# A change to a kernel

A Trainium2 kernel in raw Bass. Each change is traced through the code before it is run; then its result is given, and at the end why.

## The inputs

From the reference program:

~~~python
D_MODEL = 1024
BATCH = 1
SEQ = 512
DEPTH = 2
N_MIXERS = 2
PLE_DIM = 256
ATT_HEADS = 16
ATT_HEAD_DIM = 64
ATT_WIDTH = ATT_HEADS * ATT_HEAD_DIM
QUERY_BLOCK = 128
REC_HEADS = 8
REC_KEY_DIM = 128
REC_VAL_DIM = 128
REC_WIDTH = REC_HEADS * REC_KEY_DIM
REC_VWIDTH = REC_HEADS * REC_VAL_DIM
CHUNK = 64
N_ATT_LAYERS = (DEPTH + 1) // 2
N_REC_LAYERS = DEPTH // 2
EPS = 1e-6
DEPTH_2 = 1
HEAD_DIM = 64
N_HEADS_A = 8
N_HEADS_B = 8
WIDTH_A = N_HEADS_A * HEAD_DIM
WIDTH_B = N_HEADS_B * HEAD_DIM
ROPE_DIM = HEAD_DIM // 4
ROPE_THETA = 500000.0
IDX_HEADS = 8
IDX_DIM = 64
TOPK_MAX = 256
BLOCK_Q = 128
D_FF = 4 * D_MODEL
IN_SPLITS = (WIDTH_A, WIDTH_A, WIDTH_A,
             WIDTH_B, WIDTH_B, WIDTH_B,
             IDX_HEADS * IDX_DIM, IDX_DIM,
             IDX_HEADS,
             D_MODEL, D_MODEL)
IN_COLS = sum(IN_SPLITS)
_drawn_inputs = setup_inputs
def setup_inputs(seed=0):
    out = dict(first_inputs(seed))
    for name, value in second_inputs(seed + 1).items():
        if name != "x":
            out[name + "_2"] = value
    return out
def setup_inputs(seed=0):
    import zlib
    import numpy as np
    out = dict(_drawn_inputs(seed))
    spreads = {}
    factors = {'b_ada_2': 4.807, 'g_post_mix_2': 3.677, 'g_pre_ffn_2': 3.712, 'g_post_ffn_2': 3.82}
    for name, (base, spread) in spreads.items():
        noise = np.random.default_rng([zlib.crc32(name.encode()), seed]).standard_normal(out[name].shape)
        drawn = base * np.exp(spread * noise) if base else spread * noise
        out[name] = __import__('jax').numpy.asarray(drawn.astype(out[name].dtype))
    for name, factor in factors.items():
        out[name] = (out[name] * factor).astype(out[name].dtype)
    return out
~~~

## The kernel

This version passes the check below. Parts that the changes do not touch are left out, as marked.

~~~python
from contextlib import ExitStack
import numpy as np
import concourse.bass as bass
from concourse import mybir
P = 128
T = 512
TT = T // P
D = 1024
KT = D // P
G = 512
HD = 64
NEG = -3.0e38
# ... lines 13 to 18 stand in the diff
F32R = mybir.dt.float32r
I32 = mybir.dt.int32
ALU = mybir.AluOpType
ACT = mybir.ActivationFunctionType
AX = mybir.AxisListType
STAGES = [
    ("norm0", 8, 0, 8, 8), ("qkv0", 24, 12, 0, 0), ("g0", 0, 8, 0, 0), ("at0", 8, 0, 8, 8),
    ("outa0", 4, 2, 0, 0), ("pt0", 2, 0, 2, 2), ("outb0", 4, 2, 0, 0), ("pj0", 8, 2, 0, 0), ("ht0", 8, 0, 8, 8),
    ("pg0", 8, 4, 8, 0),
    ("norm1", 8, 0, 8, 8), ("qfi1", 24, 12, 8, 0), ("g1", 0, 8, 0, 0), ("at1", 8, 0, 8, 8),
# ... lines 29 to 35 stand in the diff
for _name, *_use in STAGES:
    BASE[_name] = tuple(_at)
    _at = [a + b for a, b in zip(_at, _use)]
CHUNKS = _at[1]
class Chain:
# ... lines 41 to 47 left out
    def after(self, ins):
        self.mark(ins)
        self.wait()
    def enter(self, i, per):
        self.start, self.per, self.turn = self.n, per, i * per
# ... lines 53 to 55 left out
def build(nc, a):
    ctx = ExitStack()
    with ctx:
# ... lines 59 to 63 left out
        slot = {x: sb(f"slot_{x}", [P, 4096]) for x in "ABC"}
        d_at = nc.sbuf_base
        slot["D"] = sb("slot_D", [P, 4096])
        feat = {x: slot[x][:, :].rearrange("p (k t) -> p k t", k=KT) for x in "ABCD"}
        tok = {x: slot[x][:, :].rearrange("p (t d) -> p t d", t=TT) for x in "ABCD"}
        xh, xl = sb("xh", [P, KT, T], F32R), sb("xl", [P, KT, T], F32R)
        y_at = nc.sbuf_base
        yh = sb("yh", [P, KT, T], F32R)
        yl_at = nc.sbuf_base
        yl = sb("yl", [P, KT, T], F32R)
# ... lines 74 to 78 left out
        ev = sb("ev", [P, 4, T])
# ... lines 80 to 94 left out
        rope_t = slot["D"][:, 3200:3264].rearrange("p (a t f) -> p a t f", a=2, t=TT)
        wsm = slot["D"][:, 0:576].rearrange("p (k n) -> p k n", k=KT)
        wsm_h = nc.alloc_sbuf_tensor_at("w_small_hi", [P, KT, 72], F32R, offset=d_at + 4 * 576)
        wsm_l = nc.alloc_sbuf_tensor_at("w_small_lo", [P, KT, 72], F32R, offset=d_at + 4 * 1152)
        ada_w = [wk[:, 0:4, :], wk[:, 4:8, :], wl[:, 0:4, :]]
# ... lines 100 to 109 stand in the diff
        r_tree = wl[:, 0:4, :].rearrange("p a (b c) -> p (a b) c", b=2)
        r_f2 = [ev[:, 3, 0:256], ev[:, 3, 256:512]]
        r_kt = [wl[:, 4 + e, 0:384] for e in range(2)]
# ... lines 113 to 120 left out
        SB, TB, OB = (0, 1, 5), (2, 3), (4, 6)
        ps = ctx.enter_context(nc.psum_tensor("banks", [P, 8, 512], F32))
        w_landed = [sem(f"w_landed{s}") for s in range(2)]
        w_split, w_ready, w_free = sem("w_split"), sem("w_ready"), sem("w_free")
        bank_full, bank_free = sem("bank_full"), sem("bank_free")
        ev_free, hi_done = sem("ev_free"), sem("hi_done")
        const_in, late_in = sem("const_in"), sem("late_in")
        dve_self, act_self = sem("dve_self"), sem("act_self")
        stored = sem("stored")
        apart = sem("apart")
        S = {}
        def sg(name):
            if name not in S:
                S[name] = sem(name)
            return S[name]
        def cols(w, c0, n=G, k0=0, kn=4):
            return w[k0 * P:(k0 + kn) * P, c0:c0 + n].rearrange("(k p) n -> p k n", p=P)
        win0, wout0 = a["att_w_in"][0], a["att_w_out"][0]
        win1, wout1 = a["rec_w_in"][0], a["rec_w_out"][0]
        win2, wout2 = a["w_in_2"][0], a["w_out_2"][0]
# ... lines 141 to 146 left out
        def _(sp):
# ... lines 148 to 161 left out
            ):
                sp.dma_start(dst, src).then_inc(const_in, 16)
            sp.dma_start(h[:, :, :], a["x"][0].rearrange("(t p) d -> p t d", p=P)).then_inc(sg("x_in"), 16)
            count = [0]
            def load(src, kn=4, n=G):
                c = count[0]
                sp.wait_ge(w_ready, c + 1)
                sp.dma_start(raw[c % 2][:, 0:kn, 0:n], src).then_inc(w_landed[c % 2], 16)
                count[0] += 1
            for c in range(24):
                if c >= 3:
                    sp.wait_ge(sg("ada_used"), c - 2)
                sp.dma_start(ada_w[c % 3], cols(wada, c // 2 * G, k0=4 * (c % 2))).then_inc(sg(f"ada_landed{c % 3}"), 16)
# ... lines 175 to 177 left out
            def load_groups(w, n, c0=0):
                if n < 4:
                    for g in range(n):
                        load(cols(w, c0 + g * G))
                        load(cols(w, c0 + g * G, k0=4))
                    return
                first = count[0]
                with sp.Fori(0, n) as g:
                    for half in range(2):
                        sp.wait_ge(w_ready, 2 * g + (first + half + 1))
                        src = w[half * 4 * P:(half + 1) * 4 * P, bass.ds(g * G + c0, G)]
                        sp.dma_start(raw[half][:, :, :], src.rearrange("(k p) n -> p k n", p=P))\
                          .then_inc(w_landed[half], 16)
                count[0] += 2 * n
            def load_beside(w, c0):
                for t in range(4):
                    for half in range(2):
                        load(cols(w, c0 + t * 256, 256, k0=4 * half), n=256)
# ... lines 196 to 202 left out
            load_groups(win1, 6)
            load_beside(win1, 3 * D)
            load_groups(wout1, 2)
            load_ple(1)
# ... lines 207 to 217 stand in the diff
                    load(cols(wff1, i * G))
                    load(cols(wff1, i * G, k0=4))
                if i > 0:
                    load(cols(wff2, 0, k0=4 * (i - 1)))
                    load(cols(wff2, G, k0=4 * (i - 1)))
# ... lines 223 to 227 left out
        def _(pool):
# ... lines 229 to 232 left out
            with pool.Fori(0, CHUNKS // 2) as i:
                for s in range(2):
                    pool.wait_ge(w_landed[s], 16 * i + 16)
                    pool.wait_ge(w_free, 2 * i + (s + 1))
                    pool.tensor_tensor(wh[s][:, :, :], raw[s][:, :, :], nothing, ALU.add).then_inc(w_split, 1)
# ... lines 238 to 241 left out
        def _(pe):
# ... lines 243 to 256 left out
            def group(n, c, feature_major, act_h=xh, act_l=xl, a0=0, chunks=2, kn=4, static=0, ready=None):
                n8, c2 = static
                for ch in range(chunks):
                    pe.wait_ge(w_ready, c + (ch + 3))
                    for m in range(4):
                        if ch == 0:
                            pe.wait_ge(bank_free, n + (m + 1))
                        for k in range(kn):
                            if ready and m == 0:
                                pe.wait_ge(ready[0], ready[1] + 4 * ch + k + 1)
                            mm = three(ps[:, (n8 + m) % 8, :], (c2 + ch) % 2, k, act_h, act_l, a0 + 4 * ch + k, m,
                                       feature_major, ch == 0 and k == 0, ch == chunks - 1 and k == kn - 1)
                        if ch == chunks - 1:
                            mm.then_inc(bank_full, 1)
                            if m == 3:
                                pe.drain().then_inc(w_free, 1)
                        elif m == 3:
                            mm.then_inc(w_free, 1)
            def groups(name, count, kinds, skip=0, **kw):
                n0, c0 = BASE[name][0] + 4 * skip, BASE[name][1] + 2 * skip
                static = (n0 % 8, c0 % 2)
                if count >= 4:
                    with pe.Fori(0, count // 2) as i:
                        for half in range(2):
                            group(8 * i + (n0 + 4 * half), 4 * i + (c0 + 2 * half), kinds,
                                  static=((n0 + 4 * half) % 8, c0 % 2), **kw)
# ... lines 283 to 285 left out
            def transposes(name, src, ready, tiles=KT, skip=0):
                n0 = BASE[name][0]
                pe.wait_ge(*ready)
                for k in range(tiles):
                    n = n0 + k
                    pe.wait_ge(bank_free, n + 1)
                    for t in range(TT):
                        tr = pe.transpose(bank(n)[:, t * P:t * P + P], src[:, t, k * P:k * P + P], ident[:, :])
# ... lines 294 to 315 stand in the diff
                            b, p, r, q = t, t // 8, t // 4 % 2, t % 4
                            hs, kw = slice(HD * r, HD * r + HD), (q + 1) * P
                            if b % 8 == 0:
                                pe.wait_ge(sg(x + "_staged"), 2 * i + (p + 1))
                            if b >= 3:
                                pe.wait_ge(sg(x + "_max"), 16 * i + (b - 2))
                            mm = pe.matmul(ps[:, SB[b % 3], 0:kw], a_q[p][hs, q * P:q * P + P], a_k[p][hs, 0:kw],
                                           start=True, stop=not bias)
                            if bias:
# ... lines 325 to 332 stand in the diff
                            if b >= 2:
                                pe.wait_ge(sg(x + "_evac"), 16 * i + (b - 1))
                            for j in range(b % 4 + 1):
                                mm = pe.transpose(ps[:, TB[b % 2], j * P:j * P + P], a_s[b % 3][:, j * P:j * P + P],
                                                  ident[:, :])
                            mm.then_inc(sg(x + "_turned"), 1)
                        if t >= 3:
                            b = t - 3
                            p, r, q = b // 8, b // 4 % 2, b % 4
                            pe.wait_ge(sg(x + "_evac"), 16 * i + (b + 1))
                            if b >= 2:
                                pe.wait_ge(sg(x + "_out"), 16 * i + (b - 1))
                            for j in range(q + 1):
                                mm = pe.matmul(ps[:, OB[b % 2], 0:HD], a_p[b % 3][:, j * P:j * P + P],
# ... lines 347 to 354 stand in the diff
            groups("qkv0", 2, False, skip=4)
            all_banks_free("at0")
            pe.wait_ge(sg("ada_acc"), 12)
            for n in range(12):
                for c in range(4):
                    mm = pe.matmul(ps[:, 7, 4 * n + c:4 * n + c + 1], ada_acc[n][:, c * P:c * P + P],
                                   one[:, :], start=True, stop=True)
            mm.then_inc(sg("ada_sum"), 1)
            pe.wait_ge(sg("fl_split"), 1)
            for t in range(TT):
                for k in range(KT):
# ... lines 366 to 368 left out
                    mm = pe.matmul(ps[:, 0, 16 * t:16 * t + 16], xl[:, k, cut], wsm_h[:, k, 0:16], start=False, stop=k == KT - 1)
            mm.then_inc(sg("fl_full"), 1)
            pe.wait_ge(sg("fl_rows"), 1)
# ... lines 372 to 378 stand in the diff
                transposes(f"pt{l}", tok_p, (sg(f"p_in{l}"), 16), tiles=2)
                groups(f"outb{l}", 1, False, act_h=yh, act_l=yl)
                n0, c0, _, _ = BASE[f"pj{l}"]
                pe.wait_ge(ev_free, BASE[f"pt{l}"][2] + 6)
# ... lines 383 to 392 left out
            with pe.Fori(0, 4) as i:
                for s in range(8):
                    for e in range(2):
# ... lines 396 to 400 left out
                        for j in range(TT):
                            cut = slice(j * P, j * P + P)
                            mm = pe.matmul(ps[:, e, cut], r_k[e][:, cut], r_q[e][:, cut], start=True, stop=True)
                        mm.then_inc(sg("lev_used"), 1)
# ... lines 405 to 407 left out
                for e in range(2):
# ... lines 409 to 411 left out
                    mm.then_inc(sg("kd_turned"), 1)
                for e in range(2):
# ... lines 414 to 417 left out
                    mm.then_inc(sg("state_add"), 1)
                for e in range(2):
# ... lines 420 to 426 left out
                    mm.then_inc(sg("rec_full"), 1)
# ... lines 428 to 431 left out
            def rope_group(n, c, u, static, **kw):
                group(n, c, True, static=static, **kw)
                for m in range(4):
                    pe.wait_ge(bank_free, n + (m + 9))
# ... lines 436 to 443 left out
            n0, c0, _, _ = BASE["va2"]
# ... lines 445 to 447 left out
            for t in range(TT):
                for k in range(KT):
# ... lines 450 to 453 left out
                    mm = pe.matmul(o, xl[:, k, cut], wsm_h[:, k, :], start=False, stop=k == KT - 1)
            mm.then_inc(sg("ki_full"), 1)
            pe.wait_ge(sg("ki_rows"), 1)
            for t in range(TT):
                mm = pe.transpose(ps[:, 1, t * P:t * P + P], ev[:, 1, t * P:t * P + P], ident[:, :])
            mm.then_inc(sg("ki_turned"), 1)
            pe.wait_ge(sg("ki_ready"), 1)
            for q in range(TT):
                kw = (q + 1) * P
                for hh in range(8):
                    b = 8 * q + hh
                    hs = slice(HD * (hh % 2), HD * (hh % 2) + HD)
                    if b >= 2:
                        pe.wait_ge(sg("idx_relu"), b - 1)
                    pe.matmul(ps[:, 2 + b % 2, 0:kw], feat["A"][hs, hh // 2, q * P:q * P + P], ev[hs, 2, 0:kw],
                              start=True, stop=True).then_inc(sg("idx_full"), 1)
            pe.wait_ge(sg("idx_relu"), 32)
            n0, c0, _, _ = BASE["b2"]
# ... lines 472 to 509 stand in the diff
                for b in range(2):
                    pe.wait_ge(bank_free, n0 + b + 1)
                    for k in range(4):
                        c = modc[:, col + 4 * b + k:col + 4 * b + k + 1]
                        mm = pe.matmul(bank(n0 + b)[:, k * P:k * P + P], c.broadcast_to([P, P]), ident[:, :],
                                       start=True, stop=True)
                    mm.then_inc(bank_full, 1)
            rows_of("ga2_0", 16)
            transposes("norm3", tok["D"], (sg("norm3_xn"), TT))
            n0, c0, u0, _ = BASE["ffn"]
            def ff1(n, c, st):
                group(n, c, True, static=st, ready=split_of("norm3"))
            def ff2(n, c, u, st, half):
                pe.wait_ge(ev_free, u)
                for g in range(2):
                    group(n + 4 * g, c + g, False, act_h=yh, act_l=yl, a0=4 * half, chunks=1,
                          static=((st[0] + 4 * g) % 8, (st[1] + g) % 2))
# ... lines 527 to 541 left out
        def _(act):
            A = Chain(act, act_self)
            act.sem_inc(bank_free, 8)
            def empty(n, dst, func=ACT.Copy, **kw):
                act.wait_ge(bank_full, n + 1)
                act.activation(dst, ps[:, n % 8, :], func, **kw).then_inc(bank_free, 1)
            def empty_to_ev(n, u, func=ACT.Copy, **kw):
                act.wait_ge(ev_free, u + 1)
                empty(n, ev[:, u % 4, :], func, **kw)
# ... lines 551 to 557 left out
            def turned_with_gain(name, gains, bias=None, tiles=KT):
                n0, _, u0, _ = BASE[name]
                for k in range(tiles):
                    if gains is None:
                        empty_to_ev(n0 + k, u0 + k)
                    else:
                        empty_to_ev(n0 + k, u0 + k, ACT.Identity, scale=gains[:, k:k + 1],
                                    bias=0.0 if bias is None else bias[:, k:k + 1])
# ... lines 566 to 568 left out
            def gated(name, **gain):
                n0, _, u0, _ = BASE[name]
                for m in range(8):
                    act.activation(feat["A"][:, m, :], feat["A"][:, m, :], ACT.Silu).then_inc(sg(name + "_silu"), 1)
# ... lines 573 to 579 left out
            def out_and_ple(l):
# ... lines 581 to 588 left out
                n0, _, u0, _ = BASE[f"pg{l}"]
                for m in range(8):
                    empty_to_ev(n0 + m, u0 + m, ACT.Sigmoid)
                    if m > 4:
# ... lines 593 to 607 stand in the diff
                            act.wait_ge(sg(x + "_max"), 16 * i + (b + 1))
                            act.activation(a_s[b % 3][:, 0:kw], a_s[b % 3][:, 0:kw], ACT.Exp, scale=-1.0,
                                           bias=nmax[:, b % 8:b % 8 + 1], accum_out=esum[:, b % 8:b % 8 + 1])\
                               .then_inc(sg(x + "_exp"), 1)
                        if t >= 2:
                            b = t - 2
                            kw = (b % 4 + 1) * P
                            act.wait_ge(sg(x + "_turned"), 16 * i + (b + 1))
                            if b >= 3:
# ... lines 617 to 624 stand in the diff
            for t in range(TT):
                square("norm0", t, h, tok["B"], sg("x_in"), 16)
            root("norm0")
            turned_with_gain("norm0", gcol[:, 0, :])
            act.dma_start(wsm[:, :, 0:16], cols(win0, 4 * D, 16, kn=KT)).then_inc(sg("fl_in"), 16)
            empty_all("qkv0", 8, lambda m: feat["A"][:, m, :], scale=HD ** -0.5)
            empty_all("qkv0", 8, lambda m: feat["B"][:, m, :], skip=8)
            empty_all("qkv0", 8, token_dst("C"), skip=16)
            act.wait_ge(sg("fl_x"), 1)
            A.after(act.activation(feat["D"][:, 5, :], feat["D"][:, 7, :], ACT.Abs))
            act.activation(feat["D"][:, 5, :], feat["D"][:, 5, :], ACT.Exp, scale=-1.0).then_inc(act_self, 1)
            A.n += 1
# ... lines 637 to 643 stand in the diff
            out_and_ple(0)
            turned_with_gain("norm1", gcol[:, 1, :])
            empty_all("qfi1", 8, lambda m: feat["A"][:, m, :])
# ... lines 647 to 650 left out
            act.wait_ge(bank_free, BASE["at1"][0] + 8)
            act.wait_ge(sg("f_ready"), KT)
            act.dma_start(ev[:, 0:2, :], a["c_levels"].rearrange("p (a s) -> p a s", a=2)).then_inc(sg("level_in"), 16)
            with act.Fori(0, 4) as i:
                for e in range(2):
                    act.wait_ge(sg("rec_full"), 2 * i + (e + 1))
                    act.sem_inc(apart, 1)
                    act.activation(r_q[e], feat["A"][:, 2 * i + e, :], ACT.Copy)
# ... lines 659 to 666 stand in the diff
                for e in range(2):
                    act.wait_ge(sg("rec_full"), 2 * i + (e + 3))
                    for j in range(TT):
                        act.sem_inc(apart, 1)
                        act.activation(r_junk[:, (4 * e + j) % 2 * P:(4 * e + j) % 2 * P + P], ps[:, 3 + e, j * P:j * P + P],
                                       ACT.Square, accum_out=stat2[:, bass.ds(i * 8 + 4 * e + j, 1)]).then_inc(sg("junk"), 1)
                        act.wait_ge(sg("junk"), 8 * i + (4 * e + j + 1))
                    act.sem_inc(apart, 1)
                    act.activation(tok["D"][:, :, bass.ds(i * 2 * P + e * P, P)],
                                   ps[:, 3 + e, :].rearrange("p (t d) -> p t d", t=TT), ACT.Copy).then_inc(sg("rec_out"), 1)
# ... lines 677 to 685 left out
            act.dma_start(slot["D"][:, 3200:3264], a["c_rope_t"]).then_inc(sg("rope_in"), 16)
            act.dma_start(wsm, cols(win2, 7 * G, 72, kn=KT)).then_inc(sg("ki_in"), 16)
# ... lines 688 to 692 left out
            n0, _, u0, _ = BASE["qi2"]
            rope_group(n0, u0, lambda m: feat["A"][:, m, :], 1.0)
            n0, _, u0, _ = BASE["qka2"]
# ... lines 696 to 706 left out
                       .then_inc(sg("idx_relu"), 1)
            empty_all("b2", 4, lambda m: feat["D"][:, m, :], scale=HD ** -0.5)
# ... lines 709 to 740 stand in the diff
            act.dma_start(grow[:, :], a["g_post_mix_2"][0].partition_broadcast(P)).then_inc(sg("grow2"), 16)
            empty_all("out2", 4, token_dst("B"))
            emptied_with_squares(2, BASE["out2"][0] + 4)
# ... lines 744 to 749 left out
            n0, _, u0, _ = BASE["ffn"]
# ... lines 751 to 768 left out
        def _(dve):
            V = Chain(dve, dve_self)
            dve.sem_inc(ev_free, 4)
            X = (xh, xl)
            Y = (yh, yl)
            def split(n, u, s, dst, k):
                dve.wait_ge(bank_free, n + 9)
                split_tile(ev[:, u % 4, :], s, dst, k).then_inc(ev_free, 1)
            def split_tile(src, s, dst, k):
                dve.tensor_copy(dst[0][:, k, :], src).then_inc(hi_done, 1)
                dve.wait_ge(hi_done, s + 1)
                return dve.tensor_tensor(dst[1][:, k, :], src, dst[0][:, k, :].bitcast(F32), ALU.subtract)
# ... lines 781 to 784 left out
            def rstd(name):
                dve.wait_ge(sg(name + "_ss"), TT)
                dve.tensor_scalar(stat[:, 4:8], stat[:, 0:4], 1.0 / D, EPS, ALU.mult, ALU.add).then_inc(sg(name + "_var"), 1)
# ... lines 788 to 792 left out
                    dve.tensor_scalar(tok["D"][:, t, :], h[:, t, :], stat[:, 12 + t:13 + t], None, ALU.mult)\
                       .then_inc(sg(name + "_xn"), 1)
            def post(l, last=None):
                rstd(f"post{l}")
                dve.wait_ge(sg(f"grow{l}"), 16)
                if l >= 2:
                    dve.wait_ge(bank_free, BASE[f"ga2_{l - 2}"][0] + 10)
                    V.after(dve.tensor_tensor(grow[:, :], grow[:, :], slot["C"][:, 0:D], ALU.mult))
# ... lines 801 to 811 left out
                    V.after(dve.tensor_tensor(e, e, feat["A"][:, m, :], ALU.mult))
# ... lines 813 to 824 left out
                    V.after(dve.tensor_tensor(e, e, tok["A"][:, t, n * G:n * G + G], ALU.mult))
# ... lines 826 to 828 left out
            def attention(x, pairs, src, strip, bias):
                per_turn = 16
                with dve.Fori(0, pairs // 2) as i:
                    V.enter(i, per_turn)
                    def stage(p):
                        if p == 0:
                            dve.sem_inc(apart, 1)
                        dve.tensor_copy(a_q[p], src[0][:, 2 * i + p, :])
                        dve.tensor_copy(a_k[p], src[1][:, 2 * i + p, :])
                        if bias:
                            for r in range(2):
                                dve.tensor_scalar(bias_q[2 * p + r][:, :], feat["D"][:, 7, :],
                                                  sel[:, bass.ds(4 * i + (2 * p + r), 1)], None, ALU.mult)
                        dve.tensor_copy(a_v[p], src[2][:, :, bass.ds(i * 2 * P + p * P, P)]).then_inc(sg(x + "_staged"), 1)
                    stage(0)
                    for t in range(20):
                        if t < 16:
                            b = t
                            kw = (b % 4 + 1) * P
                            dve.wait_ge(sg(x + "_scores"), 16 * i + (b + 1))
                            if b >= 3:
                                dve.wait_ge(sg(x + "_turned"), 16 * i + (b - 2))
                            dve.sem_inc(apart, 1)
                            dve.tensor_tensor_reduce(a_s[b % 3][:, 0:kw], ps[:, SB[b % 3], 0:kw], strip(b % 4), -1.0,
                                                     -NEG, ALU.add, ALU.min, nmax[:, b % 8:b % 8 + 1])\
                               .then_inc(sg(x + "_max"), 1)
                        if t == 3:
                            stage(1)
                        if t >= 4:
                            b = t - 4
                            q, o = b % 4, b % 8
                            dve.wait_ge(sg(x + "_exp"), 16 * i + (b + 1))
                            V.after(dve.reciprocal(rsum[:, o:o + 1], esum[:, o:o + 1]))
                            dve.wait_ge(sg(x + "_summed"), 16 * i + (b + 1))
                            dve.tensor_scalar(tok["C"][:, q, bass.ds(i * 2 * P + b // 4 * HD, HD)], ps[:, OB[b % 2], 0:HD],
                                              rsum[:, o:o + 1], None, ALU.mult).then_inc(sg(x + "_out"), 1)
                V.leave(pairs // 2)
# ... lines 866 to 941 left out
                V.mark(dve.tensor_scalar(feat["B"][:, m, :], e, lbc[:, 0, m:m + 1], lbc[:, 1, m:m + 1], ALU.mult, ALU.add))
                V.after(dve.tensor_scalar(feat["C"][:, m, :], e, lbc[:, 5, m:m + 1], lbc[:, 0, m:m + 1], ALU.mult, ALU.add))
# ... lines 944 to 961 left out
                        V.after(dve.tensor_tensor(r_q[e], r_q[e], feat["B"][:, 2 * i + e, :], ALU.mult))
# ... lines 963 to 1022 left out
            def rope_group(n, u, dst):
                for m in range(4):
# ... lines 1025 to 1030 left out
                    dve.sem_inc(ev_free, 1)
# ... lines 1032 to 1073 left out
            for q in range(1, TT):
# ... lines 1075 to 1087 left out
                V.after(dve.tensor_tensor(w, w, e, ALU.add))
                V.after(dve.tensor_scalar(strip, w, 1.0, -NEG, ALU.subtract, ALU.mult))
            dve.wait_ge(bank_free, BASE["at2"][0] + 8)
            attention("top", 4, (feat["B"], feat["B"][:, 4:8, :], tok["C"]), lambda q: isc[:, KOFF[q]:KOFF[q] + (q + 1) * P],
# ... lines 1092 to 1140 stand in the diff
            split_all("norm3", X)
            n0, _, u0, s0 = BASE["ffn"]
            n, u, s = n0, u0, s0
            for i in range(9):
                if i < 8:
                    for m in range(4):
                        dve.wait_ge(bank_free, n + m + 9)
                        e = ev[:, (u + m) % 4, :]
                        V.after(dve.tensor_tensor(e, e, e, ALU.mult))
                        split_tile(e, s + m, Y, 4 * (i % 2) + m).then_inc(ev_free, 1)
                    n, u, s = n + 4, u + 4, s + 4
                if i > 0:
                    for m in range(8):
                        dve.wait_ge(bank_free, n + m + 9)
# ... lines 1155 to 1160 left out
                        dve.sem_inc(ev_free, 1)
                    n, u = n + 8, u + 8
            post(3, last=sg("final"))
def constants():
# ... lines 1165 to 1171 left out
    levels = np.zeros((P, 8, P), np.float32)
    for l in range(1, 8):
# ... lines 1174 to 1180 stand in the diff
    ang = pos[:, None] * freq[None, :].astype(np.float32)
    cos, sin = np.cos(ang).astype(np.float32), np.sin(ang).astype(np.float32)
    fcos, fsin, perm = np.ones((P, T), np.float32), np.zeros((P, T), np.float32), np.zeros((P, P), np.float32)
# ... lines 1184 to 1208 left out
~~~

## The check

Each version is built for the chip and then run in the instruction-level simulator with its race detector on. The run must end, and the outputs must be finite and agree with the reference within bounds. A version can fail by a data race, a semaphore race, a deadlock, NaN or inf, wrong values, a read of memory that it has not written, or a refusal by the build. The simulator fills memory that was never written with NaN and refuses most reads of bytes that still belong to an earlier tile.

## Change 1, to the kernel above

~~~diff
--- before.py
+++ after.py
@@ -13,6 +13,10 @@
 EPS = 1e-6
 TOPK = min(256, T // 4)
 ISCALE = (64 ** -0.5) * (8 ** -0.5)
+STK_UNIT = [(0, 0), (1, 0), (2, 0), (2, 256)]
+STK_COLS = [512, 384, 384]
+GATE_A = [0, 1, 4, 5, 2, 3, 6, 7]
+GATE_B = [0, 4, 1, 5, 2, 6, 3, 7]
 TREE = {4: 0, 8: 128, 16: 192, 32: 224, 64: 240, 128: 248}
 KOFF = [0, 128, 384, 768]
 F32 = mybir.dt.float32
@@ -29,7 +33,7 @@
     ("outa1", 4, 2, 0, 0), ("pt1", 2, 0, 2, 2), ("outb1", 4, 2, 0, 0), ("pj1", 8, 2, 0, 0), ("ht1", 8, 0, 8, 8),
     ("pg1", 8, 4, 8, 0),
     ("norm2", 8, 0, 8, 8), ("qi2", 8, 2, 4, 0), ("qka2", 16, 4, 8, 0), ("va2", 4, 2, 0, 0),
-    ("b2", 12, 6, 0, 0), ("at2", 4, 0, 4, 4), ("merge2", 32, 12, 16, 8), ("out2", 8, 4, 0, 0), ("ga2_0", 2, 0, 0, 0),
+    ("b2", 12, 6, 0, 0), ("ga2", 0, 4, 0, 0), ("at2", 4, 0, 4, 4), ("gb2", 0, 8, 0, 0), ("merge2", 16, 4, 16, 8), ("out2", 8, 4, 0, 0), ("ga2_0", 2, 0, 0, 0),
     ("norm3", 8, 0, 8, 8), ("ffn", 96, 32, 96, 32), ("ga2_1", 2, 0, 0, 0),
 ]
 BASE, _at = {}, [0, 0, 0, 0]
@@ -100,10 +104,9 @@
         ada_acc = [wl[:, j, :] for j in range(4, 8)] + [ev[:, j, :] for j in range(4)] + [feat["D"][:, j, :] for j in range(4, 8)]
         tok_p = slot["C"][:, 0:1024].rearrange("p (t d) -> p t d", t=TT)
         tri, ones, strict, strict_neg = (grow[:, j * P:j * P + P] for j in range(4))
-        z_t = slot["A"][:, 0:2048].rearrange("p (j t) -> p j t", j=TT)
-        sp_t = slot["A"][:, 2048:4096].rearrange("p (j t) -> p j t", j=TT)
-        at_t = slot["B"][:, 0:2048].rearrange("p (j t) -> p j t", j=TT)
-        ln_t = slot["B"][:, 2048:4096].rearrange("p (j t) -> p j t", j=TT)
+        stk_sp = [[feat["A"][:, 3 * e + u, :] for u in range(3)] for e in range(2)]
+        stk_at = [[feat["A"][:, 6, :], feat["A"][:, 7, :], slot["C"][:, 0:G]],
+                  [slot["C"][:, j * D:j * D + G] for j in (1, 2, 3)]]
         isc = slot["A"][:, 2048:3328]
         level = ev[:, 0:2, :].rearrange("p a (l s) -> p (a l) s", l=4).bitcast(I32)
         r_q, r_k, r_sc, r_in = ([wk[:, 2 * j + e, :] for e in range(2)] for j in range(4))
@@ -207,11 +210,11 @@
             load_groups(win2, 1, 6 * G)
             load_groups(win2, 3)
             load_groups(win2, 3, 3 * G)
+            load_groups(win2, 2, 3656)
+            load_beside(win2, 4680)
             for n in range(2):
-                for gate, up in ((3656, a["w_up_a_2"][0]), (4680, a["w_up_b_2"][0])):
-                    load(cols(win2, gate + n * G))
-                    load(cols(win2, gate + n * G, k0=4))
-                    load(cols(up, n * G))
+                load(cols(a["w_up_a_2"][0], n * G))
+                load(cols(a["w_up_b_2"][0], n * G))
             load_groups(wout2, 2)
             for i in range(9):
                 if i < 8:
@@ -294,22 +297,22 @@
                     tr.then_inc(bank_full, 1)
             def split_of(name):
                 return ev_free, BASE[name][2] + 4
-            def beside(x, i, unit):
+            def beside(x, i, unit, tiles=2):
                 (m, k), c0 = divmod(unit, 8), BASE[x][1]
                 if k == 0:
-                    pe.wait_ge(sg(x + "_free"), 2 * i + (m + 1))
+                    pe.wait_ge(sg(x + "_free"), tiles * i + (m + 1))
                 if m == 0 and k % 4 == 0:
                     pe.wait_ge(w_ready, 2 * i + (c0 + k // 4 + 3))
                 mm = three(ps[:, 7, :], k // 4, k % 4, xh, xl, k, m, True, k == 0, k == 7)
                 if k == 7:
                     mm.then_inc(sg(x + "_full"), 1)
-                    if m == 1:
+                    if m == tiles - 1:
                         pe.drain().then_inc(w_free, 1)
-                elif m == 1 and k == 3:
+                elif m == tiles - 1 and k == 3:
                     mm.then_inc(w_free, 1)
             def all_banks_free(name):
                 pe.wait_ge(bank_free, BASE[name][0] + 8)
-            def attention(x, pairs, bias, side=None):
+            def attention(x, pairs, bias, side, tiles):
                 with pe.Fori(0, pairs // 2) as i:
                     for t in range(19):
                         if t < 16:
@@ -325,8 +328,11 @@
                                 mm = pe.matmul(ps[:, SB[b % 3], 0:kw], bias_q[2 * p + r][:, q * P:q * P + P],
                                                bias_k[:, 0:kw], start=False, stop=True)
                             mm.then_inc(sg(x + "_scores"), 1)
-                        if side and t < 17 and t != 8:
+                        if tiles == 2 and t < 17 and t != 8:
                             beside(side, i, t - (t > 8))
+                        if tiles == 4 and t < 16:
+                            beside(side, i, 2 * t, 4)
+                            beside(side, i, 2 * t + 1, 4)
                         if 2 <= t < 18:
                             b = t - 2
                             pe.wait_ge(sg(x + "_exp"), 16 * i + (b + 1))
@@ -347,8 +353,7 @@
                                                a_v[p][:, j, HD * r:HD * r + HD], start=j == 0, stop=j == q)
                             mm.then_inc(sg(x + "_summed"), 1)
                 pe.wait_ge(sg(x + "_out"), 8 * pairs)
-                if side:
-                    pe.wait_ge(sg(side + "_free"), pairs + 1)
+                pe.wait_ge(sg(side + "_free"), tiles * pairs // 2 + 1)
             pe.wait_ge(const_in, 16 * CONSTS)
             transposes("norm0", tok["D"], (sg("norm0_xn"), TT))
             groups("qkv0", 4, True, ready=split_of("norm0"))
@@ -372,7 +377,7 @@
             for t in range(TT):
                 mm = pe.transpose(ps[:, 1, t * P:t * P + P], ev[:, 0, t * P:t * P + P], ident[:, :])
             mm.then_inc(sg("fl_turned"), 1)
-            attention("fox", 8, True, "g0")
+            attention("fox", 8, True, "g0", 2)
             transposes("at0", tok["C"], (sg("fox_out"), 64))
             def out_and_ple(l):
                 groups(f"outa{l}", 1, False, act_h=yh, act_l=yl, ready=split_of(f"at{l}"))
@@ -472,38 +477,54 @@
             for g in range(3):
                 group(n0 + 4 * g, c0 + 2 * g, g < 2, static=((n0 + 4 * g) % 8, c0 % 2))
             all_banks_free("at2")
-            attention("top", 4, False)
+            attention("top", 4, False, "ga2", 4)
             transposes("at2", tok["C"], (sg("top_out"), 32), tiles=4)
             all_banks_free("merge2")
             qs, ks, vs = ev[:, 0, :], ev[:, 1, :], ev[:, 2, :].rearrange("p (t d) -> p t d", t=TT)
+            def unit_bank(e, j, t0):
+                u, o = STK_UNIT[j]
+                return ps[:, 3 * e + u, o + (t0 - j) * P:o + (TT - j) * P]
             pe.wait_ge(sg("tri_in"), 16)
             with pe.Fori(0, 4) as i:
+                for unit in range(4):
+                    beside("gb2", i, unit)
                 pe.wait_ge(sg("stk_staged"), i + 1)
-                for r in range(2):
-                    hs = slice(HD * r, HD * r + HD)
+                for e in range(2):
+                    hs = slice(HD * e, HD * e + HD)
                     for j in reversed(range(TT)):
-                        pe.matmul(ps[:, j, j * P:T], ks[hs, j * P:j * P + P], qs[hs, j * P:T], start=True, stop=True)\
-                            .then_inc(sg("stk_z"), 1)
+                        mm = pe.matmul(unit_bank(e, j, j), ks[hs, j * P:j * P + P], qs[hs, j * P:T],
+                                       start=True, stop=True)
+                        if j < 3:
+                            mm.then_inc(sg("stk_z"), 1)
+                for unit in range(4, 11):
+                    beside("gb2", i, unit)
+                for e in range(2):
+                    hs = slice(HD * e, HD * e + HD)
                     for j in reversed(range(TT)):
-                        pe.wait_ge(sg("stk_sp"), 8 * i + (4 * r + 4 - j))
-                        pe.wait_ge(sg("stk_zc"), 8 * i + (4 * r + 4 - j))
+                        pe.wait_ge(sg("stk_sp"), 6 * i + (3 * e + 3 - STK_UNIT[j][0]))
+                        pe.matmul(unit_bank(e, j, j), ks[hs, j * P:j * P + P], qs[hs, j * P:T], start=True, stop=False)
                         for j2 in range(j, TT):
-                            mm = pe.matmul(ps[:, j, j2 * P:T], tri if j2 == j else ones,
-                                           sp_t[:, j2, j2 * P:T], start=j2 == j, stop=j2 == TT - 1)
-                        mm.then_inc(sg("stk_r"), 1)
+                            u, o = STK_UNIT[j2]
+                            mm = pe.matmul(unit_bank(e, j, j2), tri if j2 == j else ones,
+                                           stk_sp[e][u][:, o:o + (TT - j2) * P], start=False, stop=j2 == TT - 1)
+                        if j < 3:
+                            mm.then_inc(sg("stk_r"), 1)
+                for unit in range(11, 16):
+                    beside("gb2", i, unit)
+                for e in range(2):
+                    hs = slice(HD * e, HD * e + HD)
+                    pe.wait_ge(sg("stk_att"), 6 * i + (3 * e + 3))
                     for j in range(TT):
-                        if j == 0:
-                            pe.wait_ge(sg("stk_att"), 8 * i + (4 * r + 4))
-                        mm = pe.matmul(ps[hs, 4, j * P:T], vs[:, j, hs], at_t[:, j, j * P:T], start=j == 0, stop=j == TT - 1)
+                        u, o = STK_UNIT[j]
+                        mm = pe.matmul(ps[hs, 6, j * P:T], vs[:, j, hs], stk_at[e][u][:, o:o + (TT - j) * P],
+                                       start=j == 0, stop=j == TT - 1)
                     mm.then_inc(sg("stk_o"), 1)
             pe.wait_ge(sg("stk_out"), 4)
+            pe.wait_ge(sg("gb2_free"), 9)
             n0, c0, _, _ = BASE["merge2"]
-            for n in range(2):
-                for b in range(2):
-                    ni, ci = n0 + 16 * n + 8 * b, c0 + 6 * n + 3 * b
-                    group(ni, ci, True, static=(ni % 8, ci % 2))
-                    group(ni + 4, ci + 2, True, act_h=yh, act_l=yl, a0=4 * b, chunks=1,
-                          static=((ni + 4) % 8, (ci + 2) % 2))
+            for g in range(4):
+                group(n0 + 4 * g, c0 + g, True, act_h=yh, act_l=yl, a0=4 * (g % 2), chunks=1,
+                      static=((n0 + 4 * g) % 8, (c0 + g) % 2))
             groups("out2", 2, False, ready=(sg("merged"), 0))
             def rows_of(name, col):
                 n0 = BASE[name][0]
@@ -593,15 +614,15 @@
                         square(f"norm{l + 1}", m - 5, h, tok["B"], sg(f"pg{l}_h"), m)
                 square(f"norm{l + 1}", 3, h, tok["B"], sg(f"pg{l}_h"), 8)
                 root(f"norm{l + 1}")
-            def beside(x, i, m):
-                act.wait_ge(sg(x + "_full"), 2 * i + (m + 1))
+            def beside(x, i, m, tiles, dst):
+                act.wait_ge(sg(x + "_full"), tiles * i + (m + 1))
                 act.sem_inc(apart, 1)
-                act.activation(feat["A"][:, 2 * i + m, :], ps[:, 7, :], ACT.Copy).then_inc(sg(x + "_free"), 1)
-            def attention(x, pairs, side=None):
+                act.activation(dst, ps[:, 7, :], ACT.Copy).then_inc(sg(x + "_free"), 1)
+            def attention(x, pairs, side, tiles, dst):
                 with act.Fori(0, pairs // 2) as i:
                     for t in range(18):
-                        if side and t == 8:
-                            beside(side, i, 0)
+                        if t in (8, 4, 12)[:tiles - 1]:
+                            beside(side, i, t * tiles // 16 - 1, tiles, dst(i, t * tiles // 16 - 1))
                         if t < 16:
                             b = t
                             kw = (b % 4 + 1) * P
@@ -617,8 +638,7 @@
                                 act.wait_ge(sg(x + "_summed"), 16 * i + (b - 2))
                             act.activation(a_p[b % 3][:, 0:kw], ps[:, TB[b % 2], 0:kw], ACT.Copy)\
                                .then_inc(sg(x + "_evac"), 1)
-                    if side:
-                        beside(side, i, 1)
+                    beside(side, i, tiles - 1, tiles, dst(i, tiles - 1))
             act.wait_ge(const_in, 16 * CONSTS)
             act.activation(stat[:, 40:48], stat[:, 32:40], ACT.Silu).then_inc(sg("c_silu"), 1)
             act.wait_ge(sg("x_in"), 16)
@@ -637,7 +657,7 @@
             A.wait()
             act.activation(feat["D"][:, 5, :], feat["D"][:, 5, :], ACT.Ln, bias=1.0).then_inc(sg("fl_ln"), 1)
             act.sem_inc(sg("g0_free"), 1)
-            attention("fox", 8, "g0")
+            attention("fox", 8, "g0", 2, lambda i, m: feat["A"][:, 2 * i + m, :])
             gated("at0")
             act.wait_ge(sg("lb_sub"), 1)
             act.activation(lbc[:, 3:5, :], lbc[:, 3:5, :], ACT.Exp).then_inc(sg("lb_exp"), 1)
@@ -659,8 +679,8 @@
                     act.activation(r_k[e], feat["C"][:, 2 * i + e, :], ACT.Copy)
                     act.activation(r_in[e].rearrange("p (t d) -> p t d", t=TT), tok["D"][:, :, bass.ds(i * 2 * P + e * P, P)],
                                    ACT.Copy).then_inc(sg("rec_staged"), 1)
-                beside("g1", i, 0)
-                beside("g1", i, 1)
+                for m in range(2):
+                    beside("g1", i, m, 2, feat["A"][:, 2 * i + m, :])
                 for e in range(2):
                     act.wait_ge(sg("kd_turned"), 2 * i + (e + 1))
                     act.activation(r_kt[e], ps[:, 3 + e, 0:384], ACT.Copy).then_inc(sg("kd_copied"), 1)
@@ -709,32 +729,39 @@
             empty_all("b2", 4, lambda m: feat["D"][:, 4 + m, :], skip=4)
             empty_all("b2", 4, lambda m: tok["C"][:, m, G:D], skip=8)
             act.dma_start(grow[:, 0:512], a["c_stick"]).then_inc(sg("tri_in"), 16)
-            attention("top", 4)
+            act.sem_inc(sg("ga2_free"), 1)
+            attention("top", 4, "ga2", 4, lambda i, m: feat["B"][:, 2 * i + GATE_A[m], :])
             turned_with_gain("at2", None, tiles=4)
+            for k in range(KT):
+                act.activation(feat["B"][:, k, :], feat["B"][:, k, :], ACT.Sigmoid).then_inc(sg("gates"), 1)
             with act.Fori(0, 4) as i:
-                for r in range(2):
-                    for j in reversed(range(TT)):
-                        z = ps[:, j, j * P:T]
-                        act.wait_ge(sg("stk_z"), 8 * i + (4 * r + 4 - j))
-                        act.wait_ge(sg("stk_free"), 2 * i + (r + 1))
-                        act.activation(z_t[:, j, j * P:T], z, ACT.Copy).then_inc(sg("stk_zc"), 1)
-                        act.activation(ln_t[:, j, j * P:T], z, ACT.Abs).then_inc(act_self, 1)
-                        act.wait_ge(act_self, A.n + 16 * i + (8 * r + 2 * (TT - 1 - j) + 1))
-                        act.activation(ln_t[:, j, j * P:T], ln_t[:, j, j * P:T], ACT.Exp, scale=-1.0).then_inc(act_self, 1)
-                        act.wait_ge(act_self, A.n + 16 * i + (8 * r + 2 * (TT - 1 - j) + 2))
-                        act.activation(ln_t[:, j, j * P:T], ln_t[:, j, j * P:T], ACT.Ln, bias=1.0).then_inc(sg("stk_ln"), 1)
-                    for j in reversed(range(TT)):
-                        act.wait_ge(sg("stk_arg"), 8 * i + (4 * r + 4 - j))
-                        act.activation(at_t[:, j, j * P:T], z_t[:, j, j * P:T], ACT.Exp).then_inc(sg("stk_att"), 1)
-            A.n += 64
+                for e in range(2):
+                    for u in (2, 1, 0):
+                        act.wait_ge(sg("stk_z"), 6 * i + (3 * e + 3 - u))
+                        w = STK_COLS[u]
+                        act.activation(stk_sp[e][u][:, 0:w], ps[:, 3 * e + u, 0:w], ACT.Abs).then_inc(sg("stk_abs"), 1)
+                    for u in (2, 1, 0):
+                        act.wait_ge(sg("stk_abs"), 6 * i + (3 * e + 3 - u))
+                        x = stk_sp[e][u][:, 0:STK_COLS[u]]
+                        act.activation(x, x, ACT.Exp, scale=-1.0).then_inc(sg("stk_exp"), 1)
+                for e in range(2):
+                    for u in (2, 1, 0):
+                        act.wait_ge(sg("stk_exp"), 6 * i + (3 * e + 3 - u))
+                        x = stk_sp[e][u][:, 0:STK_COLS[u]]
+                        act.activation(x, x, ACT.Ln, bias=1.0).then_inc(sg("stk_ln"), 1)
+                for e in range(2):
+                    for u in (2, 1, 0):
+                        act.wait_ge(sg("stk_arg"), 6 * i + (3 * e + 3 - u))
+                        w = STK_COLS[u]
+                        act.activation(stk_at[e][u][:, 0:w], ps[:, 3 * e + u, 0:w], ACT.Exp).then_inc(sg("stk_att"), 1)
             n0, _, u0, _ = BASE["merge2"]
-            for n in range(2):
-                for b in range(2):
-                    gates = feat["BC"[b]]
-                    for m in range(4):
-                        empty(n0 + 16 * n + 8 * b + m, gates[:, 4 * n + m, :], ACT.Sigmoid)
-                    for m in range(4):
-                        empty_to_ev(n0 + 16 * n + 8 * b + 4 + m, u0 + 8 * n + 4 * b + m)
+            for g in range(4):
+                for m in range(4):
+                    if g % 2:
+                        act.wait_ge(sg("gb2_free"), 9)
+                        x = feat["D"][:, GATE_B[4 * (g // 2) + m], :]
+                        act.activation(x, x, ACT.Sigmoid).then_inc(sg("gates"), 1)
+                    empty_to_ev(n0 + 4 * g + m, u0 + 4 * g + m)
             def rows_of(name, l):
                 for b in range(2):
                     empty(BASE[name][0] + b, slot["C"][:, b * G:b * G + G])
@@ -1092,49 +1119,58 @@
                       False)
             split_all("at2", Y, tiles=4)
             dve.wait_ge(sg("tri_in"), 16)
-            dve.sem_inc(sg("stk_free"), 1)
+            dve.sem_inc(sg("gb2_free"), 1)
+            qs, ks, vs = ev[:, 0, :], ev[:, 1, :], ev[:, 2, :].rearrange("p (t d) -> p t d", t=TT)
+            def diagonals(x, u):
+                return x.rearrange("p (a c) -> p a c", a=2)[:, :, 0:P] if u == 2 else x[:, 0:P].unsqueeze(1)
+            def each(mask_, u):
+                return mask_.unsqueeze(1).broadcast_to([P, 2 if u == 2 else 1, P])
             with dve.Fori(0, 4) as i:
-                V.enter(i, 2 * (4 * 2 + 4 * 2) + 2)
-                dve.tensor_copy(ev[:, 0, :], feat["D"][:, i, :])
-                dve.tensor_copy(ev[:, 1, :], feat["D"][:, i + 4, :])
-                dve.tensor_copy(ev[:, 2, :].rearrange("p (t d) -> p t d", t=TT), tok["C"][:, :, bass.ds(i * P + G, P)])\
-                   .then_inc(sg("stk_staged"), 1)
-                for r in range(2):
-                    for j in reversed(range(TT)):
-                        dve.wait_ge(sg("stk_ln"), 8 * i + (4 * r + 4 - j))
-                        V.after(dve.scalar_tensor_tensor(out=sp_t[:, j, j * P:T], in0=z_t[:, j, j * P:T], scalar=0.0,
-                                                         in1=ln_t[:, j, j * P:T], op0=ALU.max, op1=ALU.add))
-                        dg = sp_t[:, j, j * P:j * P + P]
-                        V.after(dve.tensor_tensor(dg, dg, strict, ALU.mult))
+                V.enter(i, 13)
+                dve.sem_inc(apart, 1)
+                dve.tensor_copy(qs, feat["D"][:, i, :])
+                dve.tensor_copy(ks, feat["D"][:, i + 4, :])
+                dve.tensor_copy(vs, tok["C"][:, :, bass.ds(i * P + G, P)]).then_inc(sg("stk_staged"), 1)
+                dve.wait_ge(sg("gb2_full"), 2 * i + 1)
+                dve.sem_inc(apart, 1)
+                dve.tensor_copy(feat["D"][:, i, :], ps[:, 7, :]).then_inc(sg("gb2_free"), 1)
+                for e in range(2):
+                    for u in (2, 1, 0):
+                        dve.wait_ge(sg("stk_ln"), 6 * i + (3 * e + 3 - u))
+                        x, w = stk_sp[e][u], STK_COLS[u]
+                        V.after(dve.scalar_tensor_tensor(out=x[:, 0:w], in0=ps[:, 3 * e + u, 0:w], scalar=0.0,
+                                                         in1=x[:, 0:w], op0=ALU.max, op1=ALU.add))
+                        V.after(dve.tensor_tensor(diagonals(x, u), diagonals(x, u), each(strict, u), ALU.mult))
                         dve.sem_inc(sg("stk_sp"), 1)
-                    for j in reversed(range(TT)):
-                        dve.wait_ge(sg("stk_r"), 8 * i + (4 * r + 4 - j))
-                        V.after(dve.tensor_tensor(z_t[:, j, j * P:T], z_t[:, j, j * P:T], ps[:, j, j * P:T], ALU.subtract))
-                        dg = z_t[:, j, j * P:j * P + P]
-                        V.after(dve.tensor_tensor(dg, dg, strict_neg, ALU.add))
-                        dve.sem_inc(sg("stk_arg"), 1)
-                    dve.wait_ge(sg("stk_o"), 2 * i + (r + 1))
-                    dve.sem_inc(sg("stk_free"), 1)
-                o = ev[:, 3, :]
-                V.after(dve.tensor_copy(o, ps[:, 4, :]))
-                V.after(dve.tensor_copy(yh[:, i + 4, :], o))
-                dve.tensor_tensor(yl[:, i + 4, :], o, yh[:, i + 4, :].bitcast(F32), ALU.subtract).then_inc(sg("stk_out"), 1)
+                for e in range(2):
+                    for u in (2, 1, 0):
+                        dve.wait_ge(sg("stk_r"), 6 * i + (3 * e + 3 - u))
+                        x = diagonals(ps[:, 3 * e + u, :], u)
+                        dve.tensor_tensor(x, x, each(strict_neg, u), ALU.add).then_inc(sg("stk_arg"), 1)
+                dve.wait_ge(sg("gb2_full"), 2 * i + 2)
+                dve.sem_inc(apart, 1)
+                dve.tensor_copy(feat["D"][:, i + 4, :], ps[:, 7, :]).then_inc(sg("gb2_free"), 1)
+                dve.wait_ge(sg("stk_o"), 2 * i + 2)
+                dve.sem_inc(apart, 1)
+                V.after(dve.tensor_copy(yh[:, i + 4, :], ps[:, 6, :]))
+                dve.sem_inc(apart, 1)
+                dve.tensor_tensor(yl[:, i + 4, :], ps[:, 6, :], yh[:, i + 4, :].bitcast(F32), ALU.subtract)\
+                   .then_inc(sg("stk_out"), 1)
             V.leave(4)
             n0, _, u0, s0 = BASE["merge2"]
-            for n in range(2):
-                for b in range(2):
-                    for m in range(4):
-                        dve.wait_ge(bank_free, n0 + 16 * n + 8 * b + 4 + m + 9)
-                        e, am = ev[:, (u0 + 8 * n + 4 * b + m) % 4, :], feat["A"][:, 4 * n + m, :]
-                        gate = feat["BC"[b]][:, 4 * n + m, :]
-                        if b == 0:
-                            V.after(dve.tensor_tensor(am, e, gate, ALU.mult))
-                        else:
-                            V.after(dve.tensor_tensor(e, e, gate, ALU.mult))
-                            V.after(dve.tensor_tensor(am, am, e, ALU.add))
-                        dve.sem_inc(ev_free, 1)
-            for k in range(KT):
-                split_tile(feat["A"][:, k, :], s0 + k, X, k).then_inc(sg("merged"), 1)
+            for g in range(4):
+                for m in range(4):
+                    k = 4 * (g // 2) + m
+                    dve.wait_ge(bank_free, n0 + 4 * g + m + 9)
+                    dve.wait_ge(sg("gates"), KT + (k + 1 if g % 2 else 4 * (g // 2)))
+                    e, ya = ev[:, (u0 + 4 * g + m) % 4, :], feat["B"][:, GATE_A[k], :]
+                    if g % 2 == 0:
+                        V.after(dve.tensor_tensor(ya, e, ya, ALU.mult))
+                    else:
+                        V.after(dve.tensor_tensor(e, e, feat["D"][:, GATE_B[k], :], ALU.mult))
+                        V.after(dve.tensor_tensor(e, ya, e, ALU.add))
+                        split_tile(e, s0 + k, X, k).then_inc(sg("merged"), 1)
+                    dve.sem_inc(ev_free, 1)
             post(2)
             dve.wait_ge(sg("post2"), TT)
             norm("norm3")
@@ -1174,7 +1210,7 @@
         half = 1 << (l - 1)
         levels[:, l] = (s // (2 * half) == t // (2 * half)) & (s % (2 * half) < half) & (t % (2 * half) >= half)
     levels[:, 0] = s == t
-    stick = np.concatenate([(s >= t).astype(np.float32), np.ones((P, P), np.float32), (s < t).astype(np.float32),
+    stick = np.concatenate([-(s >= t).astype(np.float32), -np.ones((P, P), np.float32), (s < t).astype(np.float32),
                             np.where(s < t, 0.0, NEG).astype(np.float32)], axis=1)
     pos = np.arange(T, dtype=np.float32)
     freq = np.float32(500000.0) ** (-np.arange(0, 16, 2, dtype=np.float32) / np.float32(16))
~~~

### Trace

1. The diff, hunk by hunk:
- Constants: `STK_UNIT`, `STK_COLS`, `GATE_A`, `GATE_B`.
- `STAGES`: adds `ga2` (4 chunks) and `gb2` (8 chunks); `merge2` becomes 16 banks, 4 chunks, 16 ev tiles, 8 splits.
- Buffers: `stk_sp` in feat A 0-5; `stk_at` in A 6-7 and the lower halves of the tok C rows.
- Loads: gate A by groups, gate B by `load_beside`, then four up-projection chunks.
- PE: `beside` takes `tiles`; the top attention computes gate A in bank 7; the stick loop uses banks 0-6, with gate B in 7; `merge2` has four one-chunk groups.
- ACT: `beside` takes a destination; gate A goes to feat B; new Abs/Exp/Ln/Exp passes; sigmoids increment `gates`.
- DVE: gate B goes to feat D; masks are applied in PSUM; the merge splits at once.
- `constants`: tri and ones are negated.

2. Do chunk counts agree? Summing `STAGES` gives 74 chunks before `ga2`, 78 before `gb2`, 86 before `merge2`, 90 before `out2`, 94 before `ffn`, 126 in all. `ga2` loads 2×2 = 4, `load_beside` 4×2 = 8, and the ups 4. All bases are even, so the static buffer `k // 4` is right. The up order a0, b0, a1, b1 matches `c0 + g` with `a0=4 * (g % 2)`. Column 3656 is 3584+64+8, and gate B starts 1024 later.

3. Does the top attention with four tiles hang? PE runs units 0-7 in t=0..3 and increments `ga2_full`. ACT at t=4 takes m = 4*4//16-1 = 0, then increments `ga2_free`, which is 2 after the initial 1. PE unit 8 at t=4 waits for `4*i + 2`, so 2 at i=0. ACT at t=4 needs only scores and turns that PE gave by t=3. The middle tiles, t=8 and 12, follow the same pattern. The final tile comes after t=17, giving 5 for the next trip's unit 0. The total is 9, equal to `tiles * pairs // 2 + 1`. For fox, `(8,)[…]` gives m=0 and the total is again 9. No cycle.

4. Does gate A overwrite unread q or k in feat B? At i=0 ACT writes B0, B1, B4, B5 at t=4, 8, 12 and the end. `stage(0)` reads B0 and B4; `stage(1)`, issued at DVE t=3, reads B1 and B5. ACT has waited for max 8 by t=7, a DVE instruction behind `stage(1)` in a FIFO queue. At i=1 the tiles are 2, 3, 6, 7, which that trip's stages read. `GATE_A[k]` reads them back correctly. The sigmoid's same-engine read of B7 is ordered: PE waits for `ga2_free` 9, transposes at2, and ACT waits for those banks.

5. Stick loop, PSUM. Unit 2 holds j=2 at 0:256 and j=3 at 256:384. Here j=3 starts and finishes before j=2's `start=True`, which by the Trainium skill's PSUM page clears bits of the bank but not data. j=3 never accumulates afterwards. For j=1, z covers 0:384, tri all of it, j2=2 covers 128:384 and j2=3 covers 256:384, each width matching its `stk_sp` slice. The negated constants give z − R. The DVE in-place mask takes one PSUM input and a 4-byte output, so it is legal.

6. Stick counters. `stk_z`, `stk_sp`, `stk_r`, `stk_arg`, `stk_att` each rise by 6 a trip, and u=2,1,0 wait for 1,2,3 (first trip) up to 24 (last). PE rewrites z in bank 3e+u after `stk_sp`, which follows DVE's waited read. PE overwrites banks in the next trip after `stk_att` 6i+6 and the next `stk_staged`. DVE's chain has 12 `V.after` for sp plus one for `yh`, which equals `V.enter(i, 13)`. ACT no longer touches `act_self` here, so dropping `A.n += 64` is consistent.

7. Gate B. PE units 4-7 produce full 2i+1; DVE copies into D[i], already staged into `qs`; unit 8 waits for free 2i+2. Units 11-15 need nothing new. DVE then copies into D[i+4], giving 2i+3 for the next trip, and 9 finally. `GATE_B` maps k=2i+m to i+4m: 0,4,1,5,2,6,3,7. `w_free` comes at units 11 and 15. It closes.

8. Merge, `gates`. ACT reaches 8 before the loop. g=0 waits for 8; g=1 for 9..12; g=2 for 12; g=3 for 13..16. `merged` comes in k order 0..7, as `out2` consumes it. xh is free: PE's last xh reads precede `gb2_full` 8. `ev` slots 0-2 were operands of the stick products, but PE holds the merge groups until `stk_out` 4.

9. Merge, freeing ev tiles. For even g, `V.after(... ya ...)` waits for completion, then `dve.sem_inc(ev_free, 1)`. For odd g the end is `split_tile(e, s0 + k, X, k).then_inc(sg("merged"), 1)` followed by `dve.sem_inc(ev_free, 1)`. In `split_tile` the last instruction is `tensor_tensor(dst[1]..., src, dst[0]...)`, which reads `src`, here `e = ev[:, (u0+4g+m) % 4, :]`. Nothing waits for that subtraction before the increment of `ev_free`; its completion increments only `merged`. Is the following increment a completion signal? By the Trainium skill's PSUM page, a semaphore operation is sequencer-only and follows dispatch, not completion, of earlier engine instructions. The existing `split` attaches `ev_free` to the subtraction itself, and the old merge waited through `V.after` before this increment.

10. Does anything else order the next writer? Take g=1, m=0, tile u0+4. ACT at g=2, m=0 writes tile u0+8, the same slot, after `ev_free >= u0+9`, which exactly this tile's increment satisfies, and after `bank_full` for n0+8. PE's group g=2 waits for `bank_free`, `w_ready` and yh data, none depending on the subtraction. ACT does not wait for `merged` here. Its `empty_to_ev` is therefore unordered with DVE's read of the slot. The same holds for m=1,2,3. After g=3, `out2` uses no ev tiles and waits for `merged`, so only g=1 is exposed.

11. Remaining places: `unsqueeze` and `broadcast_to` on access patterns keep the partition dimension first and give [P,2,P] or [P,1,P]; nothing printed refuses them. SBUF allocation does not grow.

12. Weighing: counts, tiles and arithmetic all close. The one open edge is `dve.sem_inc(ev_free, 1)` behind an unawaited read of ev at g=1, against ACT's refill at g=2. The forecast is a data race on an ev slot, provided the detector treats the bare increment as not ordered with the subtraction's completion.

Verdict before the run: it fails with a data race (chance of passing: 36 in 100).

### Result

The version failed with a data race.

~~~text
RaceCondition: Single-core race (core 0)
WRITE(ev) without proper synchronization with prior op READ(ev) which is DVE instruction #1390, but this WRITE is only synchronized with DVE instructions through #1389.
Prior Instruction I-10793 : DVE TensorTensor wait:S[hi_done]>=65 out=[dt.float32r@xl_set:[[4096, 128], [1, 512]]] in=[dt.float32@ev_set:[[2048, 128], [1, 512]], dt.float32@xh_set:[[4096, 128], [1, 512]]] op=AluOpType.subtract  update:S[merged]++1
Current Instruction I-7526 : ACT Activation wait:S[bank_full]>=209 out=[dt.float32@ev_set:[[2048, 128], [1, 512]]] in=[dt.float32@banks_set:[[4096, 128], [1, 512]], 0, 1, 0] func=ActivationFunctionType.Copy  update:S[bank_free]++1
~~~

## Trying a fix

Step 9 found it, and step 10 the overwrite. `S[hi_done]>=65` is `s0 + 1`, with `s0` 64: the subtraction of g=1, m=0. `S[bank_full]>=209` is ACT's refill for g=2, m=0, since `n0` is 200. The bare `ev_free` increment needs a wait for `merged` before it.

~~~diff
--- before.py
+++ after.py
@@ -1171,4 +1171,5 @@
                         V.after(dve.tensor_tensor(e, ya, e, ALU.add))
                         split_tile(e, s0 + k, X, k).then_inc(sg("merged"), 1)
+                        dve.wait_ge(sg("merged"), k + 1)
                     dve.sem_inc(ev_free, 1)
             post(2)
~~~

`merged` starts at 0 and rises once per subtraction in k order, so `k + 1` covers exactly the current one and those before it. The `ev_free` increment then follows the read of the slot in all eight odd tiles. DVE waits only for its own issued work, so no cycle appears, and no total changes. The remaining risk is a fault behind this one, in `out2` or `norm3`, where slots B, C and D are reused; the printed orderings there look closed. Chance of passing: 86 in 100.

The patched version passed the check.

The run confirms that the added wait removes the reported race and that no other fault shows; the patched version was not run on a chip. The patch cures the fault. It gives up DVE issuing its next instruction while an odd tile's subtraction still runs. At g=3 the wait closes no printed hazard, as `out2` already waits for `merged`. Raising `ev_free` by the subtraction and `merged` after a wait would mend the same place.

## Why change 1 failed

The deciding rule is the Trainium skill's PSUM page: a sequencer operation follows dispatch, not completion, of earlier engine instructions. In the merge before the change each ev tile's last reader stood inside `V.after`, and the splits read feat A after the loop. A chip has the same open order and could feed refilled bytes to the subtraction, corrupting the low part; not run.

The trace in hindsight. Steps 9 and 10 decided it. One slip in step 10: "PE's group g=2 waits for `bank_free`, `w_ready` and yh data". The printed merge groups pass no `ready`, so they wait only on `bank_free` and `w_ready`; yh is covered earlier by `stk_out` 4. The conclusion stands. Step 1's "masks are applied in PSUM" holds only for `strict_neg`: the multiplication by `strict` still works on `stk_sp` in SBUF. The result settles the proviso in step 12, since the detector does not count the bare increment as completion. Recounted and holding: chunk totals 74 to 126, 13 chain increments a trip, 24 stick counts, gate waits 8 to 16.

To carry over. When a merge loop is fused with a split, check that the increment freeing the source tile follows the completion of the last instruction that reads it, unless another wait holds the refill back; a bare `sem_inc` after an instruction that signals some other semaphore, with no wait or explicit drain between them, does not show that.
